# A change to a kernel

A Trainium2 kernel in raw Bass. Each change is traced through the code before it is run; then its result is given, and at the end why.

## The inputs

From the reference program:

~~~python
D_MODEL = 1024
BATCH = 1
SEQ = 256
DEPTH = 2
MEM_LEN = 256
N_EVEN = (DEPTH + 1) // 2
N_ODD = DEPTH // 2
MIX_WIDTH = D_MODEL
A_WIDTH = MIX_WIDTH // 2
A_CONV = 3
B_WIDTH = MIX_WIDTH - A_WIDTH
POOL_WINDOWS = (2, 4, 8, 16)
B_GROUP = B_WIDTH // len(POOL_WINDOWS)
IN_COLS = 3 * A_WIDTH + B_WIDTH
C_CONV = 31
XATTN_HEADS = 4
XATTN_HEAD_DIM = D_MODEL // XATTN_HEADS
D_FF = ((8 * D_MODEL // 3 + 255) // 256) * 256
N_EXPERTS = 8
TOP_K = 2
D_FF_EXPERT = 7 * D_MODEL // 2
EPS = 1e-6
HEAD_DIM = 64
ROPE_DIM = HEAD_DIM // 4
ROPE_THETA = 500000.0
NORM_EPS = 1e-6
NEG_INF = -1e30
FORCE_SCORE = 1e6
MOBA_HEADS = D_MODEL // (2 * HEAD_DIM)
MOBA_BLOCK = 256
MOBA_TOPK = 3
MOBA_QCHUNK = 32
DIFF_HEADS = D_MODEL // (4 * HEAD_DIM)
DIFF_VDIM = 2 * HEAD_DIM
DIFF_QCHUNK = 128
MOBA_W = MOBA_HEADS * HEAD_DIM
DIFF_QK_W = DIFF_HEADS * 2 * HEAD_DIM
DIFF_V_W = DIFF_HEADS * DIFF_VDIM
EVEN_IN = 3 * MOBA_W + 2 * DIFF_QK_W + DIFF_V_W
EVEN_MIX = MOBA_W + DIFF_V_W
def setup_inputs(seed=0):
    out = dict(first_inputs(seed))
    for name, value in second_inputs(seed + 1).items():
        if name != "x":
            out[name + "_2"] = value
    return out
def setup_inputs(seed=0):
    import zlib
    import numpy as np
    out = dict(_drawn_inputs(seed))
    spreads = {}
    factors = {'ev_pool_scale': 3.487,
     'od_ln_g': 2.895,
     'od_ln_b': 3.144,
     'xa_norm': 8.0,
     'xa_norm_mem': 3.671,
     'norm1_g_2': 8.0,
     'norm2_g_2': 4.464,
     'final_g_2': 8.281,
     'ev_lambda_2': 8.0,
     'ev_subln_g_2': 8.0,
     'od_cmp_pos_2': 5.312,
     'od_cmp_b1_2': 52.304,
     'od_cmp_b2_2': 64.0,
     'moe_bg_2': 8.0,
     'moe_be_2': 8.0}
    for name, (base, spread) in spreads.items():
        noise = np.random.default_rng([zlib.crc32(name.encode()), seed]).standard_normal(out[name].shape)
        drawn = base * np.exp(spread * noise) if base else spread * noise
        out[name] = jnp.asarray(drawn.astype(out[name].dtype))
    for name, factor in factors.items():
        out[name] = (out[name] * factor).astype(out[name].dtype)
    return out
~~~

## The kernel

This version passes the check below. Parts that the changes do not touch are left out, as marked.

~~~python
from contextlib import ExitStack
import concourse.bass as bass
import numpy as np
from concourse import mybir
F32 = mybir.dt.float32
I32 = mybir.dt.int32
BF16 = mybir.dt.bfloat16
ALU = mybir.AluOpType
ACT = mybir.ActivationFunctionType
AX = mybir.AxisListType
P = 128
T = 256
TC = T // P
D = 1024
KD = D // P
# ... lines 16 to 25 left out
HD = 64
MOBA_H, DIFF_H, NSA_H, NSA_KV = 8, 4, 16, 4
# ... lines 28 to 39 left out
    at = 0
# ... lines 41 to 50 left out
HP, QP = P // 2, P // 4
# ... lines 52 to 66 left out
        at, n = CONST[name]
# ... lines 68 to 140 left out
        self.b, self.n, self.freed, self.before = b, n, freed, before
class Block:
    def __init__(self, slot, landed, loads):
        self.slot, self.landed, self.loads = slot, landed, loads
        self.release = None
# ... lines 146 to 149 left out
def stacked_blocks_kernel(nc, A, consts_dram, counts_dram, slots_dram, out):
    with ExitStack() as ctx:
        def sb(name, shape, dt=F32):
            return ctx.enter_context(nc.sbuf_tensor(name, shape, dt))[:]
        def sem(name):
            return ctx.enter_context(nc.semaphore(name))
        ring = sb("ring", [P, SLOTS, SLOT])
        h = sb("h", [P, KD, T])
        xn = sb("xn", [P, KD, T])
# ... lines 159 to 162 left out
        sq = sb("sq", [P, KD, T])
        att = sb("att", [P, 12 * T])
        rstd = sb("rstd", [P, T])
        const = sb("const", [P, NCONST])
        cols = sb("cols", [P, ROW_TILES * P])
        ones = sb("ones", [P, P])
        mean_of = sb("mean_of", [P, P])
        roots = sb("roots", [P, 3, 2 * DIFF_H])
# ... lines 171 to 176 stand in the diff
        cmp_w2 = sb("cmp_w2", [P, 2, CMP_F // P, HD])
        rowbias = sb("rowbias", [1, 2, EG + E2])
        b2v = sb("b2v", [1, HD])
        lamrow = sb("lamrow", [1, 4, HD])
        lam = sb("lam", [P, 8])
        cs = sb("cs", [P, KD])
        mod = sb("mod", [P, 2, 6, KD])
        scol = sb("scol", [P, 2, 2, KD])
# ... lines 185 to 218 left out
        PBUF = 4
# ... lines 220 to 271 left out
        g_ith = kT[:, 7, 24:24 + EG * EG].rearrange("p (i g) -> p i g", i=EG)
        g_prod = kT[:, 7, 176:176 + TC * EG * EG].rearrange("p (c i g) -> p c i g", c=TC, i=EG)
# ... lines 274 to 279 stand in the diff
            home = sq.rearrange("p k t -> p (k t)") if a.in_sq else att
            return home[:, a.i % 2 * WBLK:(a.i % 2 + 1) * WBLK]
        mixed = xn
        PSB = [ctx.enter_context(nc.psum_tensor(f"bank{b}", [P, 512], F32))[:] for b in range(8)]
# ... lines 284 to 291 left out
        no_bits, late_mask, early_mask = zeros[:, 0:P], zeros[:, 0:2 * P], zeros[:, P:2 * P]
# ... lines 293 to 295 left out
        bank_full = [sem(f"bank_full{b}") for b in range(8)]
# ... lines 297 to 309 left out
        h_ready = sem("h_ready")
        sq_ready = sem("sq_ready")
        var_ready = sem("var_ready")
        sum_ready = sem("sum_ready")
        scaled_ready = sem("scaled_ready")
        std_ready = sem("std_ready")
        root_ready = sem("root_ready")
# ... lines 317 to 331 left out
        raw_ready = sem("raw_ready")
        evened = sem("evened")
# ... lines 334 to 390 left out
        def fill(b, freed=None):
            bank_n[b] += 1
            if freed is None:
                free_n[b] += 1
                freed = (bank_free[b], free_n[b])
            last_fill[b] = Fill(b, bank_n[b], freed, last_fill[b])
            return last_fill[b]
        turn_at = [0]
        IDLE_BANK = 7
        def fill_turn(freed=None):
            turn_at[0] = (turn_at[0] + 1) % 4
            return fill(turn_at[0], freed)
        def count(sem, n):
            at = tally.get(sem.name, 0)
            tally[sem.name] = at + n
            return at
        def counted(sem):
            return tally.get(sem.name, 0)
# ... lines 409 to 427 left out
        def kblk(b):
            return slot_data(b).rearrange("p (k n) -> p k n", k=KD)
        def rblk(b):
            return slot_data(b).rearrange("p (k n) -> p k n", n=D)
        def col_load(W, at, n=WBLK, to=0):
            src = W[:, at:at + n].rearrange("(k p) n -> p k n", p=P)
            return lambda b: (kblk(b)[:, :, to:to + n], src)
        def row_load(W, at, n=WBLK, to=0):
# ... lines 436 to 463 left out
        def linear(W, c0, n, done, beside=None, starts=None):
# ... lines 465 to 476 left out
        def token_linear(W, c0, n, done, beside=None):
# ... lines 478 to 489 left out
        def root_of(st, freed, bank=None):
            st.var, st.std, st.root = count(var_ready, 1), count(std_ready, 1), count(root_ready, 1)
            st.fill = fill_turn(freed) if bank is None else fill(bank, freed)
            st.idle = last_fill[IDLE_BANK]
        def sum_of(st):
            st.sum, st.spread, st.added = count(sum_ready, 1), count(spread_ready, 1), 0
        def norm(h_at, to_xn=True, shifted=False, freed=None, bank=None):
            st = Stage()
            st.h, st.raw = h_at, None
            st.sq = count(sq_ready, 4)
            st.xn = count(xn_ready, KD) if to_xn else None
            st.scaled = count(scaled_ready, KD) if shifted else None
            if freed is None:
                freed = (scaled_ready, st.scaled + KD) if shifted else (xn_ready, st.xn + KD)
            root_of(st, freed, bank)
            sum_of(st)
            return st
        def raw_norm(h_at, raw):
            even = count(evened, 2)
            st = norm(h_at, freed=(evened, even + 2))
            st.even, st.raw, st.raws = even, raw, count(raw_ready, 4)
            return st
        def column_norm(h_at, raw, bank=None):
            st = Stage()
            st.h, st.sq, st.xn, st.scaled = h_at, count(sq_ready, 4), None, None
            root_of(st, (var_ready, counted(var_ready) + 1), bank)
# ... lines 516 to 521 stand in the diff
            st = Stage()
            st.width = T
            n_steps = -(-n_hidden // HSTEP)
            st.steps = []
            st.sg, st.used = counted(sg_ready), counted(hid_used)
# ... lines 527 to 571 left out
        def wide_steps(gate_up, down, paired, placed, after_first):
# ... lines 573 to 575 left out
            for d in range(N1 // 2 + 1):
                x = Stage()
                x.up_part = count(up_parted, 1) if d == N1 // 2 and not paired else None
                banks = ROUND_BANKS[d % 2]
# ... lines 580 to 615 left out
        ROUND_BANKS, RESULT_BANKS = ((0, 1, 2), (3, 6, 7)), (4, 5)
# ... lines 617 to 642 left out
        def maps(units, turned_at, begun=False, pairs=None):
# ... lines 644 to 714 left out
        ffn.units = [f for x in ffn.steps for f in x.units]
# ... lines 716 to 719 left out
        pw1.units = []
        for i in range(4):
            b = block(col_load(A["od_pw1_w"][0], i * T, T), col_load(A["od_pw1_w"][0], D + i * T, T, T))
            fs = [fill_turn((glu_ready, 2 * i + 2)), fill_turn((sg_ready, count(sg_ready, 2) + 2))]
# ... lines 724 to 728 left out
        conv.sq, conv.scaled = count(sq_ready, 4), None
# ... lines 730 to 738 left out
        route1.fill = fill_turn()
# ... lines 740 to 794 left out
        moe1[-1].h = counted(h_ready)
        moe1[-1].out = result_fills()
        moe1_last = len(blocks)
        slots_open[0] = SLOTS
        twin = Stage()
# ... lines 800 to 806 stand in the diff
            st = Stage()
            st.l = l
            st.norm = norm(h_at, shifted=True)
# ... lines 810 to 885 left out
            prev.h = counted(h_ready)
            prev.out = four_fills(h_ready)
            count(sg_ready, sum(2 if x.paired else 4 for x in st.groups))
            assert ada_made[0] == 2 * ADA_BLOCKS and not ada_left
            st.blocks_end = len(blocks)
            st.h = counted(h_ready)
# ... lines 892 to 899 stand in the diff
        MW = MOBA_H * HD
        units = []
        for n in range(4):
# ... lines 903 to 908 left out
            for s in range(2):
                for m in range(TC):
                    for half in range(2):
                        if n < 2:
                            hd = 2 * (2 * n + s) + half
                            u.values.append((2 * half + s, m, slice(half * HD, (half + 1) * HD), s * T,
                                             vtok[:, m, hd * HD:(hd + 1) * HD], m == 0, m == TC - 1))
                        else:
                            hd = 2 * (n - 2) + s
                            u.values.append((2 * half + s, m, slice(0, P), s * T,
                                             vtok[:, m, MW + hd * P:MW + (hd + 1) * P],
                                             m == 0 and half == 0, m == TC - 1 and half == 1))
# ... lines 921 to 927 stand in the diff
        ev2.va = token_linear(W2, 2 * MW, MW, proj_ready)
        ev2.att.score_fills(units[0], (6, 7))
        ev2.att.score_fills(units[1], (6, 7))
        ev2.vb = token_linear(W2, 5 * MW, MW, proj_ready)
# ... lines 932 to 935 left out
        ev2.sq, ev2.sub = count(sq_ready, 2), count(mix_ready, 2)
        ev2.heads = Stage()
        root_of(ev2.heads, (root_ready, counted(root_ready) + 1))
        ev2.spread = [fill_turn((mix_ready, ev2.sub + i + 1)) for i in range(2)]
        ev2.out = linear(A["ev_w_out_2"][0], 0, D, h_ready)
# ... lines 941 to 947 stand in the diff
        b.release = (bank_full[fs[1].b], fs[1].n)
        od2.kc, od2.vc = Stage(), Stage()
# ... lines 950 to 955 stand in the diff
            b = block(col_load(W3, QW + 2 * KW * (1 + i)))
            st.done = counted(proj_ready)
# ... lines 958 to 960 left out
            b.release = (bank_full[st.vu[-1][2].b], st.vu[-1][2].n)
            od2.kv.append(st)
        od2.gate_fill = fill_turn((gates_ready, 1))
        od2.q = linear(W3, 0, QW, proj_ready)
        for st in od2.kv:
            st.dup = counted(dup_ready)
            st.dup_fills = [fill(6 + g, (dup_ready, count(dup_ready, 1) + 1)) for g in range(2)]
        od2.q.rots = [fill(4 + i % 2) for i in range(4)]
        od2.q.rope = count(rope_ready, 4)
        od2.blk = count(blk_ready, 2)
        od2.cmp = []
# ... lines 972 to 985 left out
        for i, st in enumerate(od2.cmp):
            st.hid = count(cmp_ready, 2)
            st.hfill = fill_turn((cmp_ready, st.hid + 2))
        units = []
# ... lines 990 to 1004 left out
        od2.att = maps(units, (att, z[:, 8:14, :].rearrange("p k t -> p (k t)")), begun=True, pairs=SCORE_PAIRS)
        od2.att.score_fills(units[0], SCORE_PAIRS[0])
        for i, st in enumerate(od2.cmp):
            st.out = count(cmp_ready, 2)
            st.ofill = fill_turn((cmp_ready, st.out + 2))
        od2.csoft = count(csoft_ready, 4)
        od2.by_block = fill(5, (blockwise_ready, 1))
        od2.att.score_fills(units[1], SCORE_PAIRS[1])
        od2.cscore = fill(5, (csoft_ready, od2.csoft + 1))
        od2.att.rest(lambda: fill(TURN_BANKS[1], (csoft_ready, od2.csoft + 4)))
        od2.out = linear(A["od_w_out_2"][0], 0, D, h_ready)
# ... lines 1016 to 1053 left out
        def _(sp):
            def released(b):
                if b.release is not None:
                    sp.wait_ge(*b.release)
# ... lines 1058 to 1100 left out
            for st in moe2:
                group = None
                for i in range(at, st.blocks_end):
                    if i == moe1_last + 1:
                        sp.wait_ge(spread_ready, twin.spread + 1)
                    if i == moe2[0].blocks_end + 2:
                        sp.wait_ge(spread_ready, od2.norm.spread + 1)
# ... lines 1108 to 1140 left out
        def _(pool):
            nc.gpsimd.memset(ones[:], 1.0).then_inc(ones_set, 1)
            nc.gpsimd.memset(no_bits, 0.0).then_inc(ones_set, 1)
# ... lines 1144 to 1149 left out
        def _(pe):
            def open_bank(f):
                if f.before is not None:
                    pe.wait_ge(*f.before.freed)
                return PSB[f.b]
            def landed(b):
                pe.wait_ge(slot_landed[b.slot], b.landed)
            def unit(b, u, f, x, ready=None, middle=None):
                ps = open_bank(f)
                for c in range(2):
                    if c and middle is not None:
                        middle()
                    for k in range(KD):
                        if ready is not None and c == 0:
                            ready(k)
                        mm = nc.tensor.matmul(ps[:, c * T:(c + 1) * T],
# ... lines 1166 to 1171 stand in the diff
            def raws(st):
                return lambda k: pe.wait_ge(raw_ready, st.raws + k // 2 + 1)
            def raw_unit(st, i, b, u, f):
                if i == 0:
                    unit(b, u, f, st.raw, raws(st), lambda: pe_mean_squares(st, 0))
                    spread_root(st)
# ... lines 1178 to 1187 left out
            def pe_linear(st, x, ready):
                for i, (b, u, f) in enumerate(st.units):
                    if u == 0:
                        landed(b)
                    unit(b, u, f, x, ready if i == 0 else None)
                    sums_beside(st, i)
# ... lines 1194 to 1207 left out
            def normed(st):
                return lambda k: pe.wait_ge(xn_ready, st.xn + k + 1)
            def means(f, x, n, ready):
                ps = open_bank(f)
                for k in range(n):
                    if k == n - 2:
                        busy(conv.idle, 22)
                    pe.wait_ge(ready, k + 1)
                    mm = nc.tensor.matmul(ps[:, 0:T], mean_of[:], x[:, k, :], start=k == 0, stop=k == n - 1)
                mm.then_inc(bank_full[f.b], 1)
            def busy(idle, n):
                if idle is not None:
                    pe.wait_ge(*idle.freed)
                for _ in range(n):
                    nc.tensor.matmul(PSB[IDLE_BANK], no_bits, zero_row, start=True, stop=True)
            def spread_roots(to, first, done=spread_ready):
                for i in range(to.shape[1] // P):
                    mm = nc.tensor.transpose(to[:, i * P:(i + 1) * P], roots[:, 1, first + i:first + i + 1].to_broadcast([P, P]),
                                             ident)
                mm.then_inc(done, 1)
            def pe_mean_squares(st, n=10):
                if n:
                    busy(st.idle, n)
                pe.wait_ge(sum_ready, st.sum + 1)
                ps = open_bank(st.fill)
                for c in range(TC):
                    for j in range(2):
                        mm = nc.tensor.matmul(ps[:, c:c + 1], sq[:, j, c * P:(c + 1) * P], mean_of[:, 0:1],
                                              start=j == 0, stop=j == 1)
                mm.then_inc(bank_full[st.fill.b], 1)
            def spread_root(st):
                pe.wait_ge(root_ready, st.root + 1)
                spread_roots(PSB[st.fill.b][:, T:2 * T], 0)
# ... lines 1241 to 1243 left out
            def pe_norm(st, n=10):
                pe_mean_squares(st, n)
                pe_roots(st)
                busy(st.idle, 4 if st.scaled is not None else 2)
# ... lines 1248 to 1290 left out
            def pe_maps(st):
                units = st.units
                def scores(u):
# ... lines 1294 to 1303 left out
                    def late_rows(half, s):
                        q, k = u.score[half] if u.joint else u.score[s][half]
                        to = late[half] if u.joint else late[half][:, s * T:(s + 1) * T]
# ... lines 1307 to 1365 left out
            def pe_memory_kv(st, of=None):
                def ready(k):
                    pe.wait_ge(memn_ready, st.memn + k + 1)
# ... lines 1369 to 1388 left out
            def gate_up(x, of=None):
                landed(x.gate)
                landed(x.up)
                for j, f in enumerate(x.units):
                    ps = open_bank(f)
                    src = xn if of is None or j >= 2 else of.raw
                    ready = None if of is None else {0: raws(of), 2: normed(of)}.get(j)
# ... lines 1396 to 1417 left out
            def last_down(st):
# ... lines 1419 to 1422 left out
                for m in range(KD):
                    f = st.y[m // 2]
                    for j in range(x.n):
                        mm = nc.tensor.matmul(PSB[f.b][:, m % 2 * T:(m % 2 + 1) * T], rblk(x.down)[:, j, m * P:(m + 1) * P],
                                              hid[:, (st.n_steps - 1) % 2, j, :], start=False, stop=False,
                                              skip_group_check=True)
# ... lines 1429 to 1647 left out
            def open_y(st):
                pe.wait_ge(ones_set, 3)
                for f in st.y:
                    nc.tensor.matmul(open_bank(f), no_bits, zero_row, start=True, stop=False,
                                     skip_group_check=True)
            def close_y(st):
                for f in st.y:
                    nc.tensor.matmul(PSB[f.b], no_bits, zero_row, start=False, stop=True,
                                     skip_group_check=True).then_inc(bank_full[f.b], 1)
# ... lines 1657 to 1806 left out
            def pe_more():
                pe.wait_ge(excess_ready, 1)
                with pe.If(pe.value_load(order[0:1, E1:E1 + 1], min_val=0, max_val=T) > CAPS[0]):
                    for f in moe1[-1].out:
                        pe.wait_ge(*f.freed)
                    nc.tensor.matmul(PSB[0], no_bits, zero_row, start=True, stop=True).then_inc(more_down, 1)
                    for m, (rank, at, w) in enumerate(MORE):
# ... lines 1814 to 1819 left out
                        for half in range(2):
                            nc.tensor.matmul(PSB[4 + half], no_bits, zero_row, start=True, stop=False,
                                             skip_group_check=True)
# ... lines 1823 to 1841 left out
                        for half in range(2):
                            nc.tensor.matmul(PSB[4 + half], no_bits, zero_row, start=False, stop=True,
                                             skip_group_check=True).then_inc(more_full, 1)
# ... lines 1845 to 1920 left out
            pe_linear(pw2, mixed, lambda k: pe.wait_ge(mix_ready, conv.mix + k + 1))
# ... lines 1922 to 1930 left out
            for st in moe1:
# ... lines 1932 to 1942 left out
                for d, x in enumerate(st.doubles):
                    def middle():
                        if d:
                            for c in st.doubles[d - 1].c:
                                turn_chunk(c)
                        elif st.i:
                            scatter_slots(moe1[st.i - 1], st.i)
                        if d == 2:
                            place_slots(st)
# ... lines 1952 to 1956 left out
                if st.i + 1 < E1:
                    gather_tokens(moe1[st.i + 1])
# ... lines 1959 to 1980 stand in the diff
            pe.wait_ge(lam_ready, 1)
            ps = open_bank(ev2.lam_fill)
            nc.tensor.matmul(ps[:, 0:2], ones[0:1, :], lam[0:1, 6:8], start=True, stop=True)\
                .then_inc(bank_full[ev2.lam_fill.b], 1)
            pe_linear(r[3], xn, None)
# ... lines 1986 to 1999 left out
            for i in range(DIFF_H):
                pe.wait_ge(sq_ready, ev2.sq + i // 2 + 1)
                for c in range(TC):
                    mm = nc.tensor.matmul(ps[:, TC * i + c:TC * i + c + 1], sq[:, i, c * P:(c + 1) * P], mean_of[:, 0:1],
                                          start=True, stop=True)
            mm.then_inc(bank_full[f.b], 1)
            pe.wait_ge(root_ready, ev2.heads.root + 1)
            for i, f in enumerate(ev2.spread):
# ... lines 2008 to 2021 stand in the diff
                    rotate(od2.kc, 8)
            ps = open_bank(od2.gate_fill)
# ... lines 2024 to 2115 left out
            pe_linear(od2.out, mixed, lambda k: pe.wait_ge(mix_ready, od2.att.mix + k + 1))
# ... lines 2117 to 2126 left out
        def _(act):
            def full(f):
                act.wait_ge(bank_full[f.b], f.n)
                return PSB[f.b]
            def squares(st, x):
                for u in range(4):
                    act.wait_ge(h_ready, st.h - 3 + u)
                    nc.scalar.activation(sq[:, 2 * u:2 * u + 2, :], x[:, 2 * u:2 * u + 2, :], ACT.Square)\
                        .then_inc(sq_ready, 1)
            def root(st, n=TC):
                act.wait_ge(var_ready, st.var + 1)
                nc.scalar.activation(roots[:, 1, 0:n], roots[:, 0, 0:n], ACT.Sqrt).then_inc(std_ready, 1)
            def shift_rows(st, shift):
                for k in range(KD):
                    act.wait_ge(scaled_ready, st.scaled + k + 1)
                    nc.scalar.activation(xn[:, k, :], xn[:, k, :], ACT.Identity, bias=shift(k)).then_inc(xn_ready, 1)
            def copy_unit(st, dst, i, scale=None, of=None):
                b, u, f = st.units[i]
                d = dst(i)
                if of is not None and i < 2:
                    act.wait_ge(evened, of.even + i + 1)
                ps = full(f)[:, 0:2 * T]
                if len(d.shape) == 3:
                    ps = ps.rearrange("p (c t) -> p c t", c=2)
                if scale is None:
# ... lines 2152 to 2157 stand in the diff
            def pairs(x, at_chunk=0):
                return lambda i: x[:, at_chunk + 2 * i:at_chunk + 2 * i + 2, :]
            def tokens(c0=0):
                return lambda i: vtok[:, i % TC, c0 + i // TC * WBLK:c0 + (i // TC + 1) * WBLK]
            def act_attention(st, q_unit):
                def exps(j):
                    act.wait_ge(score_ready, st.score + j.i + 1)
                    p = p_att[:, j.i % PBUF]
                    for c in range(TC):
                        ins = nc.scalar.activation(p[:, c, 0:j.W], p[:, c, 0:j.W], ACT.Exp,
                                                   bias=mx[:, j.i % PBUF, c:c + 1], accum_out=den[:, j.i % PBUF, c:c + 1])
# ... lines 2169 to 2198 left out
            def act_maps(st):
                units = st.units
                def exps(u):
                    for half, f in enumerate(u.late_fill):
                        act.wait_ge(score_ready, st.score + 3 * u.i + half + 1)
                        for s in range(2):
                            at = 4 + 2 * half + s
                            ins = nc.scalar.activation(u.late[half][:, s, :], PSB[f.b][:, s * T:(s + 1) * T], ACT.Exp,
                                                       bias=u.less[:, at:at + 1], accum_out=u.mass[:, at:at + 1])
# ... lines 2208 to 2241 left out
            def act_gates(units, first=0, last=None, w=T, of=None):
                for i in range(first, len(units) if last is None else last):
                    if of is not None and i < 2:
                        act.wait_ge(evened, of.even + i + 1)
# ... lines 2246 to 2261 left out
            def silu(to, r, rows_, *tiles):
                for t in tiles:
                    act.wait_ge(*r.tile[t])
                nc.scalar.activation(to, PSB[r.fill.b][rows_, :], ACT.Silu).then_inc(sg_ready, 1)
# ... lines 2266 to 2304 left out
            def act_tokens_by_row(fills, of=None):
                for i, f in enumerate(fills):
                    to = xn_tok[:, i // 2, i % 2 * 512:(i % 2 + 1) * 512]
# ... lines 2308 to 2312 left out
                    else:
                        act.wait_ge(root_ready, of.root + 1)
                        nc.scalar.activation(to, full(f), ACT.Copy, scale=roots[:, 1, i // 2:i // 2 + 1]).then_inc(xtok_ready, 1)
# ... lines 2316 to 2431 left out
            for i in range(4):
# ... lines 2433 to 2436 left out
                else:
                    act.wait_ge(evened, norm_od.even + 2)
                for c in range(2):
                    nc.scalar.activation(sg[:, c, :], PSB[f.b][:, c * T:(c + 1) * T], ACT.Sigmoid,
                                         bias=col("od_pw1_b", KD + 2 * i + c)).then_inc(sg_ready, 1)
            act_memory_kv(kv1)
            for u in range(4):
                act.wait_ge(centred, u + 1)
                nc.scalar.activation(sq[:, 2 * u:2 * u + 2, :], conv_y[:, 2 * u:2 * u + 2, :], ACT.Square)\
                    .then_inc(sq_ready, 1)
# ... lines 2447 to 2488 left out
            squares(twin, h)
            root(twin, 2 * TC)
            shift_rows(twin, lambda k: mod[:, 0, 0, k:k + 1])
# ... lines 2492 to 2498 stand in the diff
            exps, rest = act_maps(ev2.att)
            copy_unit(ev2.va, tokens(), 0)
# ... lines 2501 to 2503 left out
            copy_units(ev2.vb, tokens(MW))
            rest()
            for u in range(2):
                act.wait_ge(mix_ready, ev2.att.mix + 2 + u + 1)
                nc.scalar.activation(sq[:, 2 * u:2 * u + 2, :], mixed[:, 4 + 2 * u:6 + 2 * u, :], ACT.Square)\
                    .then_inc(sq_ready, 1)
            root(ev2.heads, 2 * DIFF_H)
            act_experts(moe2[0])
# ... lines 2512 to 2519 stand in the diff
                    .then_inc(proj_ready, 1)
                for b, c, f in st.vu:
# ... lines 2522 to 2533 left out
            for i, st in enumerate(od2.cmp):
                ps = full(st.hfill)
                for fc in range(CMP_F // P):
                    src, bias = ps[:, 2 * fc * QP:2 * (fc + 1) * QP], col("od_cmp_b1_2", 2 * i + fc)
# ... lines 2538 to 2546 left out
            for i, st in enumerate(od2.cmp):
                ps = full(st.ofill)
                if i == 0:
                    for hb in range(2):
                        half = slice(hb * HD, (hb + 1) * HD)
                        nc.scalar.activation(kcmp[half, :, :, hb, :].rearrange("p c o n -> p o c n"),
                                             ps[half, 0:2 * QP].rearrange("p (o c n) -> p o c n", o=2, c=2),
                                             ACT.Identity, bias=col("cmp_b2k", 0)[half]).then_inc(cmp_ready, 1)
                else:
                    for e in range(2):
                        nc.scalar.activation(vcmp[:, :, e, :], ps[:, 0:2 * HD].rearrange("p (c d) -> p c d", c=2),
                                             ACT.Identity, scale=con("rowhalf")[:, e:e + 1]).then_inc(cmp_ready, 1)
# ... lines 2559 to 2571 left out
            act.wait_ge(root_ready, final2.root + 1)
            for half in range(2):
                nc.scalar.activation(x_tok[:, 0, half * 512:(half + 1) * 512], full(out_fills[2 * half]), ACT.Copy,
                                     scale=roots[:, 1, 0:1]).then_inc(rows_out[0], 1)
# ... lines 2576 to 2579 left out
        def _(dve):
# ... lines 2581 to 2587 left out
            def chain(ins):
                after(step(ins))
            def full(f):
                dve.wait_ge(bank_full[f.b], f.n)
                return PSB[f.b]
# ... lines 2593 to 2600 left out
            def mend_root(st, n):
# ... lines 2602 to 2606 left out
                nc.vector.scalar_tensor_tensor(y, a, 1.5, y, ALU.add, ALU.mult).then_inc(root_ready, 1)
# ... lines 2608 to 2611 left out
            def add_squares(st, upto=3):
                while st.added < upto:
                    st.added += 1
                    j = st.added
                    dve.wait_ge(sq_ready, st.sq + j + 1)
# ... lines 2617 to 2621 left out
            def raw_pair(st, g, i):
                dve.wait_ge(h_ready, st.h - 3 + i)
                for k in (2 * i, 2 * i + 1):
                    ins = nc.vector.tensor_scalar(st.raw[:, k, :], h[:, k, :], g(k), None, ALU.mult)
                ins.then_inc(raw_ready, 1)
            def squares_behind(st, i):
                if st is None:
                    return
                if st.raw is not None:
# ... lines 2631 to 2636 stand in the diff
            def normalise_raw(st, first):
                add_squares(st)
                root = root_rows(st)
                chain(nc.vector.tensor_copy(rstd, root))
                even(first)
                dve.wait_ge(raw_ready, st.raws + 4)
                for u in range(4):
# ... lines 2644 to 2650 stand in the diff
                else:
                    add_squares(st)
                    root = root_rows(st)
                if given is not None:
                    dve.wait_ge(*given)
                dve.wait_ge(h_ready, st.h)
# ... lines 2657 to 2662 stand in the diff
            def steps_beside(steps):
                for x in steps:
                    if x is not None:
                        ada_step(x)
            def add_units(st, then=None):
                for i, (b, u, f) in enumerate(st.units):
# ... lines 2669 to 2671 left out
                    nc.vector.tensor_tensor(hp, full(f).rearrange("p (c t) -> p c t", c=2), hp, ALU.add)\
                        .then_inc(h_ready, 1)
                    squares_behind(then, i)
            def add_chunks(fills, s, op0, op1=ALU.add, then=None):
                for i, f in enumerate(fills):
# ... lines 2677 to 2681 left out
                    ins.then_inc(h_ready, 1)
                    squares_behind(then, i)
            def add_sums(fills, then):
                for i, f in enumerate(fills):
                    hp = h[:, 2 * i:2 * i + 2, :]
                    nc.vector.tensor_tensor(hp, full(f).rearrange("p (c t) -> p c t", c=2), hp, ALU.add)\
                        .then_inc(h_ready, 1)
# ... lines 2689 to 2799 left out
            def paired_product(st, s):
                x = st.steps[s]
                to = token_buffer(x)
# ... lines 2803 to 2817 left out
            def triple_first(st, x, weights=None):
                c0 = x.c[0]
                to = token_buffer(c0)
# ... lines 2821 to 2834 left out
            def triple_third(st, x, weights=None):
                c1 = x.c[1]
                to = token_buffer(c1)
# ... lines 2838 to 2840 left out
                tile_product(to[0:HP, :], c1, x.three, slice(HP, P), 2, 3, weights=weights).then_inc(c1.made[0], 1)
# ... lines 2842 to 2857 left out
            def add_scattered(st):
                dve.wait_ge(h_ready, st.h)
                for i, f in enumerate(st.out):
                    hp = h[:, 2 * i:2 * i + 2, :]
                    nc.vector.tensor_tensor(hp, full(f).rearrange("p (c t) -> p c t", c=2), hp, ALU.add)\
                        .then_inc(h_ready, 1)
            def ada_columns(adas):
                for a in adas:
                    l, b = a.i // ADA_BLOCKS, a.i % ADA_BLOCKS
                    c0 = b * (WBLK // P)
                    to = mod[:, l].rearrange("p m k -> p (m k)")[:, c0:c0 + 4]
# ... lines 2869 to 3021 left out
            def dve_experts(st):
# ... lines 3023 to 3036 left out
                def paired_group_product(x, i):
                    c = x.c[i]
                    to, ps = token_buffer(c), full(c.pair.fill)
# ... lines 3040 to 3074 left out
            def dve_excess(st):
# ... lines 3076 to 3078 left out
                with dve.If(dve.value_load(most2[0:1, l:l + 1], min_val=0, max_val=T) > GROUP_CAP):
                    dve.wait_ge(h_ready, st.h)
# ... lines 3081 to 3115 left out
            def dve_more():
                PER = 4 + HC * N1 + 2 + 4
                dve.wait_ge(excess_ready, 1)
                dve.wait_ge(h_ready, twin.h)
# ... lines 3120 to 3134 left out
            def turned_tokens(i, f):
                nc.vector.tensor_copy((h, memT)[i // 4][:, 2 * (i % 4):2 * (i % 4) + 2, :],
                                      full(f).rearrange("p (c t) -> p c t", c=2)).then_inc(h_ready, 1)
# ... lines 3138 to 3165 left out
            root = PSB[norm_mem.fill.b][:, T:2 * T]
            for u in range(4):
                mp = memT[:, 2 * u:2 * u + 2, :]
                nc.vector.tensor_tensor(mp, mp, twice(root), ALU.mult).then_inc(mem_scaled, 1)
# ... lines 3170 to 3242 left out
            root = root_rows(conv)
# ... lines 3244 to 3257 left out
            for st in moe1:
# ... lines 3259 to 3275 left out
                            after_it = moe1[st.i + 1]
                            take_slots(after_it.rank, after_it.width).then_inc(gather_ready, 1)
                if not st.paired:
# ... lines 3279 to 3284 stand in the diff
            nc.vector.scalar_tensor_tensor(v12, v1, EPS, ps[:, 1, :], ALU.mult, ALU.add).then_inc(var_ready, 1)
            mend_root(twin, 2 * TC)
            dve.wait_ge(spread_ready, twin.spread + 1)
            dve.wait_ge(h_ready, twin.h)
# ... lines 3289 to 3294 stand in the diff
                                                     ALU.mult, ALU.mult)
                if k % 2:
                    ins.then_inc(h_ready, 1)
            prod = sq[0:1, 0, 0:2 * HD].rearrange("p (i d) -> p i d", i=2)
# ... lines 3299 to 3322 left out
            for i, f in enumerate(ev2.spread):
                y = mixed[:, 4 + 2 * i:6 + 2 * i, :]
                nc.vector.scalar_tensor_tensor(y, y, subg, full(f).rearrange("p (c t) -> p c t", c=2), ALU.mult, ALU.mult)\
                    .then_inc(mix_ready, 1)
# ... lines 3327 to 3333 stand in the diff
            for i, pos in enumerate(("pos_k", "pos_v")):
                if i:
                    dve.wait_ge(proj_ready, od2.vc.done + 1)
# ... lines 3337 to 3381 left out
            dve.wait_ge(root_ready, final2.root + 1)
# ... lines 3383 to 3411 left out
~~~

## The check

Each version is built for the chip and then run in the instruction-level simulator with its race detector on. The run must end, and the outputs must be finite and agree with the reference within bounds. A version can fail by a data race, a semaphore race, a deadlock, NaN or inf, wrong values, a read of memory that it has not written, or a refusal by the build. The simulator fills memory that was never written with NaN and refuses most reads of bytes that still belong to an earlier tile. The race detector takes semaphore waits and drains, with what follows from them, as order. Queue order serves between TensorE's matmuls and transposes, except in the row-tile case below; on another engine it does not order a compute instruction's write after an earlier compute instruction's read, whatever the distance. It also counts as data races, when nothing orders them, two engines on one PSUM bank and 32-partition quadrant, reads included; two matmuls from different row tiles of one tiling mode into one bank and quadrant; and two Pool instructions in which different Q7 cores both read or both write the same 16 partitions, the cores being counted from each operand's start partition. A wait on an engine's compute instruction covers its earlier compute instructions. Most reads of SBUF or PSUM bytes last written under another tensor's name are refused, padding included.

## Change 1, to the kernel above

~~~diff
--- before.py
+++ after.py
@@ -171,6 +171,7 @@
         twin_mean = sb("twin_mean", [P, KD, 2])
         twin_scale = sb("twin_scale", [P, KD])
         zeros = sb("zeros", [P, 512], BF16)
+        shift_out = sb("shift_out", [P, 2, 2])
         router1 = sb("router1", [P, KD, E1])
         router2 = sb("router2", [P, 2, KD, EG + E2])
         gate_w = sb("gate_w", [P, KD, 3 * NSA_H])
@@ -274,6 +275,7 @@
         g_order, g_load = kT[:, 7, 232:232 + EG], kT[:, 7, 236:236 + EG]
         comb_by = kT[:, 7, 224:224 + TC * EPG].rearrange("p (c n) -> p c n", c=TC)
         order_f = kT[:, 7, 128:128 + E1 + 1]
+        raw_shifted = att[:, 0:KD * (T + 2)].rearrange("p (k t) -> p k t", k=KD)
         def flat(i, g, n):
             return rt[:, i].rearrange("p c n -> p (c n)")[:, 0:g * n].rearrange("p (g n) -> p g n", g=g)
         def ada_acc(a):
@@ -516,6 +518,11 @@
             st.sum, st.added = count(sum_ready, 1), 0
             st.raw, st.raws = raw, count(raw_ready, 4)
             return st
+        def raw_units(st, units, banks):
+            st.raw_units = [(b, u, [f, fill(bank, f.freed)]) for (b, u, f), bank in zip(units, banks)]
+            b, u, fills = st.raw_units[-1]
+            b.release = (bank_full[fills[1].b], fills[1].n)
+            st.raws, st.even = count(raw_ready, 4), count(evened, 2)
         N1 = E1_FF // HSTEP
         chunks = []
         def ffn_steps(n_hidden, gate_up, down, ada_at=(), after_first=None):
@@ -800,7 +807,7 @@
         twin.h = counted(h_ready)
         twin.sq, twin.xn, twin.scaled = count(sq_ready, 4), count(xn_ready, KD), count(scaled_ready, KD)
         twin.spread = count(spread_ready, 1)
-        root_of(twin, (scaled_ready, twin.scaled + KD))
+        root_of(twin, (evened, counted(evened) + 2))
         twin.again = fill_turn((h_ready, twin.h + 4))
         count(h_ready, 4)
         def experts(l, h_at):
@@ -892,8 +899,10 @@
             return st
         W2 = A["ev_w_in_2"][0]
         ev2 = Stage()
-        def rope_linear(W, c0, n):
+        def rope_linear(W, c0, n, raw=None):
             st = linear(W, c0, n, proj_ready)
+            if raw is not None:
+                raw_units(raw, st.units, (4, 5))
             st.rots = [fill(4 + i % 4) for i in range(len(st.units))]
             st.rope = count(rope_ready, len(st.units))
             return st
@@ -921,7 +930,8 @@
             u.scaler = None if n < 2 else "lambda"
             u.evac = (slice(0, 2 * T), mixed[:, 2 * n:2 * n + 2, :])
             units.append(u)
-        ev2.ropes = [rope_linear(W2, at * MW, MW) for at in (0, 1, 3)]
+        ev2.ropes = [rope_linear(W2, 0, MW, twin)]
+        ev2.ropes += [rope_linear(W2, at * MW, MW) for at in (1, 3)]
         ev2.lam_fill = fill_turn()
         ev2.ropes.append(rope_linear(W2, 4 * MW, MW))
         ev2.att = maps(units, (att, kT.rearrange("p k t -> p (k t)")), begun=True)
@@ -941,7 +951,7 @@
         moe2 = [experts(0, ev2.out.end)]
         W3 = A["od_w_in_2"][0]
         od2 = Stage()
-        od2.norm = norm(moe2[0].h, shifted=True)
+        od2.norm = norm(moe2[0].h, shifted=True, freed=(evened, counted(evened) + 2))
         QW, KW = NSA_H * HD, NSA_KV * HD
         b = block(col_load(W3, QW))
         fs = [fill_turn((proj_ready, count(proj_ready, 1) + 1)) for _ in range(2)]
@@ -950,6 +960,7 @@
         od2.kc.units, od2.vc.units = [(b, 0, fs[0])], [(b, 1, fs[1])]
         od2.kc.rots, od2.kc.rope = [fill(4)], count(rope_ready, 1)
         od2.kc.done, od2.vc.done = fs[0].freed[1] - 1, fs[1].freed[1] - 1
+        raw_units(od2.norm, [(b, 0, fs[0]), (b, 1, fs[1])], (5, 6))
         od2.kv = []
         for i in range(2):
             st = Stage()
@@ -1166,6 +1177,18 @@
                                               kblk(b)[:, k, u * T + c * P:u * T + (c + 1) * P], x[:, k, :],
                                               start=k == 0, stop=k == KD - 1)
                 mm.then_inc(bank_full[f.b], 1)
+            def shifted_unit(st, i, ready=None, middle=None):
+                b, u, fills = st.raw_units[i]
+                for c, f in enumerate(fills):
+                    if c and middle is not None:
+                        middle()
+                    ps = open_bank(f)
+                    for k in range(KD):
+                        if ready is not None and c == 0:
+                            ready(k)
+                        mm = nc.tensor.matmul(ps[:, 0:T + 2], kblk(b)[:, k, u * T + c * P:u * T + (c + 1) * P],
+                                              raw_shifted[:, k, :], start=k == 0, stop=k == KD - 1)
+                    mm.then_inc(bank_full[f.b], 1)
             def sums_beside(st, i):
                 if st.beside[i] is not None:
                     ada_sums(st.beside[i].ada)
@@ -1959,22 +1982,25 @@
                 down_chunk(x.c[0])
             scatter_slots(moe1[-1], E1)
             pe_more()
-            ps = open_bank(twin.fill)
-            nc.tensor.matmul(ps[:, 0:2 * TC], no_bits, no_bits[:, 0:2 * TC], start=True, stop=False, skip_group_check=True)
-            for k in range(KD):
-                if k % 2 == 0:
-                    pe.wait_ge(sq_ready, twin.sq + k // 2 + 1)
-                for c in range(TC):
-                    mm = nc.tensor.matmul(ps[:, 2 * c:2 * c + 2], sq[:, k, c * P:(c + 1) * P], twin_mean[:, k, :],
-                                          start=False, stop=k == KD - 1, skip_group_check=True)
-            mm.then_inc(bank_full[twin.fill.b], 1)
-            busy(twin.idle, 5)
-            pe.wait_ge(root_ready, twin.root + 1)
-            spread_roots(ps[:, T:2 * T], 2)
-            spread_roots(open_bank(twin.again)[:, 0:T], 0, bank_full[twin.again.b])
+            def twin_means():
+                ps = open_bank(twin.fill)
+                nc.tensor.matmul(ps[:, 0:2 * TC], no_bits, no_bits[:, 0:2 * TC], start=True, stop=False, skip_group_check=True)
+                for k in range(KD):
+                    if k % 2 == 0:
+                        pe.wait_ge(sq_ready, twin.sq + k // 2 + 1)
+                    for c in range(TC):
+                        mm = nc.tensor.matmul(ps[:, 2 * c:2 * c + 2], sq[:, k, c * P:(c + 1) * P], twin_mean[:, k, :],
+                                              start=False, stop=k == KD - 1, skip_group_check=True)
+                mm.then_inc(bank_full[twin.fill.b], 1)
+            def twin_spread():
+                pe.wait_ge(root_ready, twin.root + 1)
+                spread_roots(PSB[twin.fill.b][:, T:2 * T], 2)
+                spread_roots(open_bank(twin.again)[:, 0:T], 0, bank_full[twin.again.b])
             r = ev2.ropes
-            pe_linear(r[0], xn, normed(twin))
-            pe_linear(r[1], xn, None)
+            landed(r[0].units[0][0])
+            shifted_unit(twin, 0, raws(twin), twin_means)
+            shifted_unit(twin, 1, None, twin_spread)
+            pe_linear(r[1], xn, normed(twin))
             rotate(r[0], 0)
             pe_linear(r[2], xn, None)
             rotate(r[1], 4)
@@ -2008,14 +2034,13 @@
                 spread_roots(open_bank(f), 4 * i, bank_full[f.b])
             pe_linear(ev2.out, mixed, lambda k: pe.wait_ge(mix_ready, ev2.sub + k // 2 - 1) if k in (4, 6) else None)
             pe_experts(moe2[0])
-            pe_norm(od2.norm)
             landed(od2.kc.units[0][0])
-            unit(*od2.kc.units[0], xn, normed(od2.norm))
-            unit(*od2.vc.units[0], xn)
+            shifted_unit(od2.norm, 0, raws(od2.norm), lambda: pe_mean_squares(od2.norm, 0))
+            shifted_unit(od2.norm, 1, None, lambda: spread_root(od2.norm))
             for i, st in enumerate(od2.kv):
                 b, u, f = st.ku
                 landed(b)
-                unit(b, u, f, xn)
+                unit(b, u, f, xn, normed(od2.norm) if i == 0 else None)
                 for b, c, f in st.vu:
                     token_unit(b, c, f, xn, KW, KW)
                 if i == 0:
@@ -2152,6 +2177,13 @@
                     nc.scalar.copy(d, ps).then_inc(f.freed[0], 1)
                 else:
                     nc.scalar.activation(d, ps, ACT.Copy, scale=scale).then_inc(f.freed[0], 1)
+            def copy_shifted(st, to, scale=1.0):
+                for i, (b, u, fills) in enumerate(st.raw_units):
+                    act.wait_ge(evened, st.even + i + 1)
+                    for c, f in enumerate(fills):
+                        ins = nc.scalar.activation(to[:, 2 * i + c, :], full(f)[:, 0:T], ACT.Identity, scale=scale,
+                                                   bias=shift_out[:, i, c:c + 1])
+                    ins.then_inc(fills[0].freed[0], 1)
             def copy_units(st, dst, scale=None):
                 for i in range(len(st.units)):
                     copy_unit(st, dst, i, scale)
@@ -2492,7 +2524,7 @@
             act.wait_ge(lam_step, 1)
             nc.scalar.activation(lam[0:1, 4:6], lam[0:1, 2:4], ACT.Exp).then_inc(lam_step, 1)
             r = ev2.ropes
-            copy_units(r[0], pairs(z), HD ** -0.5)
+            copy_shifted(twin, z, HD ** -0.5)
             copy_units(r[1], pairs(z, 4))
             copy_units(r[2], pairs(z, 8), HD ** -0.5)
             copy_units(r[3], pairs(z, 12))
@@ -2512,8 +2544,7 @@
             squares(od2.norm, h)
             root(od2.norm)
             shift_rows(od2.norm, lambda k: mod[:, 1, 0, k:k + 1])
-            copy_units(od2.kc, pairs(z, 8))
-            copy_units(od2.vc, pairs(z, 10))
+            copy_shifted(od2.norm, z[:, 8:12, :])
             for i, st in enumerate(od2.kv):
                 f = st.ku[2]
                 nc.scalar.copy(z[:, 12 + 2 * i:14 + 2 * i, :], full(f).rearrange("p (c t) -> p c t", c=2))\
@@ -2631,6 +2662,21 @@
                     raw_pair(st, st.g, i)
                 if i >= 2:
                     add_squares(st, 1 if i == 2 else 3)
+            def raw_with_shift(st, g, shift):
+                nc.vector.tensor_copy(raw_shifted[:, :, T:T + 2], shift.unsqueeze(2).to_broadcast([P, KD, 2]))
+                for i in range(4):
+                    dve.wait_ge(h_ready, st.h - 3 + i)
+                    for k in (2 * i, 2 * i + 1):
+                        ins = nc.vector.tensor_scalar(raw_shifted[:, k, 0:T], h[:, k, :], g(k), None, ALU.mult)
+                    ins.then_inc(raw_ready, 1)
+            def even_shifted(st, root, scale=1.0):
+                chain(nc.vector.tensor_copy(rstd, root))
+                for i, (b, u, fills) in enumerate(st.raw_units):
+                    for c, f in enumerate(fills):
+                        ps = full(f)
+                        nc.vector.tensor_scalar(shift_out[:, i, c:c + 1], ps[:, T:T + 1], scale, None, ALU.mult)
+                        ins = nc.vector.tensor_tensor(ps[:, 0:T], ps[:, 0:T], rstd, ALU.mult)
+                    ins.then_inc(evened, 1)
             def even(f):
                 ps = full(f).rearrange("p (c t) -> p c t", c=2)
                 nc.vector.tensor_tensor(ps, ps, twice(rstd), ALU.mult).then_inc(evened, 1)
@@ -2644,7 +2690,7 @@
                     at = slice(2 * u, 2 * u + 2)
                     nc.vector.tensor_tensor(xn[:, at, :], st.raw[:, at, :], twice(root), ALU.mult).then_inc(xn_ready, 2)
                 dve.wait_ge(xn_ready, st.xn + KD)
-            def normalise(st, g, shifted=False, given=None, rooted=False):
+            def normalise(st, g, shifted=False, given=None, rooted=False, then=None):
                 if rooted:
                     dve.wait_ge(spread_ready, st.spread + 1)
                     root = PSB[st.fill.b][:, T:2 * T]
@@ -2657,6 +2703,8 @@
                 for k in range(KD):
                     nc.vector.scalar_tensor_tensor(xn[:, k, :], h[:, k, :], g(k), root, ALU.mult, ALU.mult)\
                         .then_inc(scaled_ready if shifted else xn_ready, 1)
+                if then is not None:
+                    then(root)
                 dve.wait_ge(xn_ready, st.xn + KD)
             def vec(name, at_row=0):
                 return lambda k: col(name, at_row + k)
@@ -3279,6 +3327,7 @@
                     add_halves(st)
             add_scattered(moe1[-1])
             dve_more()
+            raw_with_shift(twin, lambda k: twin_scale[:, k:k + 1], mod[:, 0, 0, :])
             ps = full(twin.fill)[:, 0:2 * TC].rearrange("p (c m) -> p m c", m=2)
             v1, v12 = roots[:, 0, 0:TC], roots[:, 0, TC:2 * TC]
             chain(nc.vector.tensor_scalar(v1, ps[:, 0, :], EPS, None, ALU.add))
@@ -3289,6 +3338,7 @@
             for k in range(KD):
                 nc.vector.scalar_tensor_tensor(xn[:, k, :], h[:, k, :], twin_scale[:, k:k + 1], PSB[twin.fill.b][:, T:2 * T],
                                                ALU.mult, ALU.mult).then_inc(scaled_ready, 1)
+            even_shifted(twin, PSB[twin.fill.b][:, T:2 * T], HD ** -0.5)
             ps = full(twin.again)[:, 0:T]
             for k in range(KD):
                 ins = nc.vector.scalar_tensor_tensor(h[:, k, :], h[:, k, :], col("final_norm", k), ps,
@@ -3327,7 +3377,9 @@
                 dve.wait_ge(mix_ready, ev2.sub + i + 1)
             add_chunks([f for b, u, f in ev2.out.units], lambda k: mod[:, 0, 2, k:k + 1], ALU.mult, then=moe2[0].norm)
             dve_experts(moe2[0])
-            normalise(od2.norm, lambda k: scol[:, 1, 0, k:k + 1], shifted=True)
+            raw_with_shift(od2.norm, lambda k: scol[:, 1, 0, k:k + 1], mod[:, 1, 0, :])
+            normalise(od2.norm, lambda k: scol[:, 1, 0, k:k + 1], shifted=True,
+                      then=lambda root: even_shifted(od2.norm, root))
             step(nc.vector.memset(cmp_blk[:, :, :, :, NCMP:], 0.0))
             step(nc.vector.memset(kcmp, 0.0))
             rotary(od2.kc, 8)
~~~

### Trace

1. The hunks in order.
 - `shift_out` [P,2,2] F32: 16 bytes a partition.
 - `raw_shifted`: a view of `att`, columns 0 to 8·258 = 2064 of 3072.
 - `raw_units`: a second fill per unit in a given bank; counts `raw_ready` by 4 and `evened` by 2; resets the block's release.
 - `twin` fill is freed by `evened`, no longer `scaled_ready`.
 - `rope_linear` takes `raw`; `ropes[0]` uses banks 4 and 5.
 - `od2.norm` is freed by `evened`; its kc and vc units use banks 5 and 6.
 - PE: `shifted_unit`, `twin_means`, `twin_spread`; r[1] becomes the first xn reader; for od2 it is kv[0].
 - ACT: `copy_shifted` into z[0:4] and z[8:12].
 - DVE: `raw_with_shift`, `even_shifted`, a `then` hook in `normalise`, and calls at twin and od2.

2. Is the arithmetic the same? The old value was W·(h·g·rstd + shift). `raw_shifted[:, k, 0:T]` holds h·g and columns T and T+1 hold shift, so the product gives W·(h·g) in 0:T and W·shift in column T. `even_shifted` multiplies 0:T by `rstd`. ACT computes `scale`·ps + `shift_out`, and `shift_out` is ps[:,T]·scale. For twin both scales are `HD ** -0.5`; for od2 both are 1.0. The shifts `mod[:, 0, 0, :]` and `mod[:, 1, 0, :]` equal those of `shift_rows`. The gains are `twin_scale` and `scol[:, 1, 0]`, as in the normal path. Equal up to rounding.

3. Are the destinations right? The old `unit` put weight columns `u*T + c*P` into columns c·T of one bank. Now c=0 goes to `fills[0]` and c=1 to `fills[1]`. `to[:, 2*i+c]` gives z[0..3] for twin; for od2, kc fills z[8],z[9] and vc z[10],z[11]. These match the old pairs.

4. Are the matmuls legal? 258 fp32 columns are 1032 bytes, inside one 2 KiB bank. Each fill has its own bank, and `start=k == 0` clears only that bank, so interleaving `twin_means` or `pe_mean_squares` between c=0 and c=1 touches no open group. On DVE, `tensor_tensor(ps, ps, rstd)` has one PSUM input, as the Trainium skill's PSUM page requires. The ACT bias is a [P,1] SBUF column. Legal.

5. Do the `evened` numbers agree? `root_of(twin, (evened, counted(evened) + 2))` reads E+2. No printed line up to the rope call counts `evened`, so `raw_units` gets `st.even` = E. DVE increments once per unit: E+1, E+2. For od2 the same gap holds only a block, fills and `proj_ready`/`rope_ready` counts. `raw_ready` gets R+1..R+4 through i = 0..3, and PE waits `raws + k // 2 + 1`: k=0 needs R+1, k=3 R+2, k=7 R+4. The shift copy precedes the first increment on DVE, so that wait covers it.

6. Bank fill order. For twin the `raw_units` fills of 4 and 5 come before `st.rots`, which takes 4 and 5 again. PE issues shifted unit 0 (turn bank, 4), unit 1 (turn bank, 5), r[1], then `rotate(r[0], 0)`. The rotation's `before` is the raw fill, freed by `proj_ready`, which ACT increments after reading both banks of a unit. For od2 bank 4 belongs to the kc rotation, 5 and 6 to the raw units; the dup fills of 6 come later. Consistent.

7. Could bank 4 still be in use from `pe_more` when the raw fill starts? `pe_more` writes `PSB[4 + half]` outside the fill accounting. The bank-4 matmul follows the c=0 loop, which waited R+4. Those increments stand after `dve_more()` on DVE, so a wait on them covers its reads and what it waited for.

8. Deadlock at twin. PE: unit 0 c=0 needs raw_ready; `twin_means` needs ACT's squares, which need h; unit 0 c=1; unit 1 c=0; `twin_spread` needs root_ready; unit 1 c=1. DVE: raw writes, then `full(twin.fill)`, var_ready, mend, spread_ready, scaled writes, then `even_shifted`, which waits all four fills. None depends on evened. r[1] reopening the twin bank waits E+2, and reopening the again bank waits h_ready, which DVE reaches after `full(twin.again)`; PE filled that in `twin_spread`. ACT waits scaled, then lam_step, then evened; DVE reaches lam without r[0]'s copies. No cycle.

9. Deadlock at SP? It waits twin's spread before block `moe1_last + 1`, which is r[1]'s; r[0]'s block is `moe1_last`, loaded earlier. For od2 the held block is `blocks_end + 2`, the second kv block, and PE spreads before touching kv. The release on `fills[1]` of the last unit is PE's last read of the block.

10. Deadlock at od2. `pe_mean_squares` needs sum_ready, from DVE's add_squares, either behind the h adds or inside `normalise`; neither waits for these banks. Then root, spread, scaled, `then(root)`, and only after that the xn_ready wait; ACT's shift_rows needs only scaled. Closes.

11. Does the root row survive until copied? `PSB[twin.fill.b][:, T:2*T]` is copied to `rstd` before any `evened`, and the bank is reopened only at E+2. In od2 the same freed pair guards it. The `chain` waits for the copy, so `rstd` is complete before `tensor_tensor` reads it, and that same wait covers the scaled pass's reads of h before h is rewritten by final_norm.

12. Conflicts between ACT and DVE: ACT reads unit i's banks only after E+i+1, whose instruction is the last of both chunks. DVE is then in other banks. `shift_out` is rewritten at od2, after the whole of moe2, whose inputs descend from ACT's r[0] copies; ordered.

13. Is `att` free? Before twin, `add_scattered` waits the last moe1 output banks, so PE's earlier reads are covered. `ada_acc` also uses `att`; its schedule is in left-out lines. After twin, `att` serves as the turned maps in `ev2.att`, whose scores come after `r[0]` and hence after raw reads on PE. At od2, `even_shifted` itself waits all four bank_full counts, so later DVE writes to `att` follow PE's reads.

14. Are `mod`, `scol` and h settled when DVE reads them early? `h_ready` waits precede each h read. If the moe2 adds pass `then=od2.norm`, `squares_behind` waits squares that ACT made after h_ready, which covers older DVE writes. The body of `dve_more` is left out; if its branch ran and wrote h without a closing wait, the read would be unordered, but no printed line shows that.

15. Forecast: nothing printed fails. The riskiest access is the write of `raw_shifted` over `att`, closed ahead by the bank waits of `add_scattered` and behind by `full(f)` in `even_shifted`. The remaining doubt lies in left-out users of `att` and in `dve_more`. A data race is the likeliest alternative; a pass is expected.

Verdict before the run: it passes the check (chance of passing: 77 in 100).

### Result

The version passed the check.

## Why change 1 passed

A near version failed with a data race:

~~~text
RaceCondition: Single-core race (core 0)
WRITE(ring) without proper synchronization with prior op READ(ring) which is PE instruction #5259, but this WRITE is only synchronized with PE instructions through #5256. The current op is SDMA packets on HWDGE queue of SP (qSPDynamicHW) engines 0,1,2,3,4,5,6,7,8,9,10,11,12,13,14,15 (#387 on engine 0).
Prior Instruction I-11020 :  PE Matmult wait:S[h_ready]>=60 out=[dt.float32@bank5_set:[[512, 128], [1, 258]]] in=[dt.float32@att_set:[[3072, 128], [1, 258]], dt.float32@ring_set+384:[[28672, 128], [1, 128]]] start_tensor_calc=True stop_tensor_calc=False tile_size=(128, 128) tile_position=(0, 0) 
[cut]
~~~

From that version to this one:

~~~diff
--- before.py
+++ after.py
@@ -521,4 +521,6 @@
         def raw_units(st, units, banks):
             st.raw_units = [(b, u, [f, fill(bank, f.freed)]) for (b, u, f), bank in zip(units, banks)]
+            b, u, fills = st.raw_units[-1]
+            b.release = (bank_full[fills[1].b], fills[1].n)
             st.raws, st.even = count(raw_ready, 4), count(evened, 2)
         N1 = E1_FF // HSTEP
@@ -2664,4 +2666,5 @@
                 nc.vector.tensor_copy(raw_shifted[:, :, T:T + 2], shift.unsqueeze(2).to_broadcast([P, KD, 2]))
                 for i in range(4):
+                    dve.wait_ge(h_ready, st.h - 3 + i)
                     for k in (2 * i, 2 * i + 1):
                         ins = nc.vector.tensor_scalar(raw_shifted[:, k, 0:T], h[:, k, :], g(k), None, ALU.mult)
~~~

The easiest break is the weight block in `ring`. `shifted_unit`, like `unit`, reads it in two passes per unit, but the second now fills a bank of its own, with its own `bank_full` count, after a middle callback. A release tied to the unit's original bank fires after the first pass, while the second still has to read. The line that keeps it right is `b.release = (bank_full[fills[1].b], fills[1].n)`, the end of the last pass; SP waits on it through `released`.

The near version lacked it. It also lacked `dve.wait_ge(h_ready, st.h - 3 + i)`, which orders reads of `h` and has no part in this message. The message names a DMA WRITE to `ring` against a PE read into bank5, 258 columns wide, at `ring_set+384`. That offset is `u*T + c*P` = 256 + 128, so u=1, c=1; only the twin call, with banks `(4, 5)`, puts that in bank 5, and `start_tensor_calc=True` makes it k=0. The write was ordered through PE #5256, the reader is #5259. Likely #5256 is the second transpose of the pair that raises `spread_ready`, with the two for `twin.again` between; SP does wait on `spread_ready`. The release set in `linear` is left out, so that it meant the first pass is an inference. The deciding rule, that a wait covers an engine only up to the instruction waited on, comes from the check and the message.

On a chip. No chip run of this version is shown, and a pass in the simulator leaves that open.

The trace in hindsight. The forecast was right. Step 9 decided it: "The release on `fills[1]` of the last unit is PE's last read of the block" is the release line that the near version lacked. Step 14 ("`h_ready` waits precede each h read") rests on the other added line; whether its absence alone would have failed is not shown. Step 12 has one false phrase: at od2 `shift_out` is rewritten after `moe2[0]` only, not "after the whole of moe2", since SP's loop over `moe2` loads od2's blocks before a later stage; the ordering it argues needs only `moe2[0]`. Recounted: 8·258 = 2064 of 3072 columns; 258·4 = 1032 bytes; `evened` E+1 and E+2; `raw_ready` R+1 at k=0, R+2 at k=3, R+4 at k=7. Step 15 ranked the overlay on `att` as the riskiest access and passed over the `ring` slot, although step 9 had closed it. Steps 13 and 14 rested on left-out lines (`ada_acc`'s schedule, the body of `dve_more`); the pass settles both for the simulated run, though whether `dve_more`'s branch was taken is not shown.

To carry over. When a change spreads the passes of one matmul unit over several banks, check that the release of the loaded weight block waits for the last pass, not for the bank that used to end the unit.
